# A change to a kernel

A Trainium2 kernel in raw Bass. Each change is traced through the code before it is run; then its result is given, and at the end why.

## The inputs

From the reference program:

~~~python
D_MODEL = 1024
BATCH = 1
SEQ = 512
DEPTH = 1
HGRN_HEADS = 4
HGRN_DK = 128
HGRN_DV = 128
HGRN_WIDTH = HGRN_HEADS * HGRN_DV
HGRN_CHUNK = 64
ATT_HEADS = 8
ATT_DH = 64
ATT_WIDTH = ATT_HEADS * ATT_DH
IDX_HEADS = 8
IDX_DIM = 64
TOPK_MAX = 256
Q_BLOCK = 128
N_BUCKETS = 32
MAX_DISTANCE = 128
MIX_WIDTH = HGRN_WIDTH + ATT_WIDTH
FFN_HIDDEN = -(-8 * D_MODEL // (3 * 256)) * 256
EPS = 1e-6
PROJ_SIZES = (HGRN_HEADS * HGRN_DK,
              HGRN_HEADS * HGRN_DK,
              HGRN_WIDTH,
              HGRN_WIDTH,
              ATT_WIDTH,
              ATT_WIDTH,
              ATT_WIDTH,
              IDX_HEADS * IDX_DIM,
              IDX_DIM,
              IDX_HEADS)
PROJ_TOTAL = sum(PROJ_SIZES)
PROJ_SPLITS = tuple(int(v) for v in np.cumsum(PROJ_SIZES)[:-1])
kernel_name = "hymba_hgrn2_dsa_sandwich_block"
_drawn_inputs = setup_inputs
def setup_inputs(seed: int = 0) -> dict:
    key = jax.random.key(seed)
    ks = jax.random.split(key, 14)
    f32 = jnp.float32
    n = lambda k, shape, s: jax.random.normal(k, shape, f32) * s
    return {
        "x": n(ks[0], (BATCH, SEQ, D_MODEL), 1.0),
        "w_in": n(ks[1], (DEPTH, D_MODEL, PROJ_TOTAL), D_MODEL ** -0.5),
        "lb_logits": n(ks[2], (DEPTH + 1, HGRN_HEADS * HGRN_DK), 0.5),
        "hgrn_gnorm": 1.0 + n(ks[3], (DEPTH, HGRN_DV), 0.1),
        "rel_bias": n(ks[4], (N_BUCKETS, ATT_HEADS), 0.5),
        "w_o": n(ks[5], (DEPTH, MIX_WIDTH, D_MODEL), MIX_WIDTH ** -0.5),
        "norm_pre_mix": 1.0 + n(ks[6], (DEPTH, D_MODEL), 0.1),
        "norm_post_mix": 1.0 + n(ks[7], (DEPTH, D_MODEL), 0.1),
        "norm_pre_ffn": 1.0 + n(ks[8], (DEPTH, D_MODEL), 0.1),
        "norm_post_ffn": 1.0 + n(ks[9], (DEPTH, D_MODEL), 0.1),
        "w_gate": n(ks[10], (DEPTH, D_MODEL, FFN_HIDDEN), D_MODEL ** -0.5),
        "w_up": n(ks[11], (DEPTH, D_MODEL, FFN_HIDDEN), D_MODEL ** -0.5),
        "w_down": n(ks[12], (DEPTH, FFN_HIDDEN, D_MODEL), FFN_HIDDEN ** -0.5),
    }
def setup_inputs(seed=0):
    import zlib
    import numpy as np
    out = dict(_drawn_inputs(seed))
    spreads = {}
    factors = {}
    for name, (base, spread) in spreads.items():
        noise = np.random.default_rng([zlib.crc32(name.encode()), seed]).standard_normal(out[name].shape)
        drawn = base * np.exp(spread * noise) if base else spread * noise
        out[name] = __import__('jax').numpy.asarray(drawn.astype(out[name].dtype))
    for name, factor in factors.items():
        out[name] = (out[name] * factor).astype(out[name].dtype)
    return out
~~~

## The kernel

This version passes the check below. Parts that the changes do not touch are left out, as marked.

~~~python
from contextlib import ExitStack
import numpy as np
import concourse.bass as bass
from concourse import mybir
P = 128
F32 = mybir.dt.float32
F32R = mybir.dt.float32r
U32 = mybir.dt.uint32
ALU = mybir.AluOpType
ACT = mybir.ActivationFunctionType
HEADS_A, DK = 4, 128
HEADS_B, DH = 8, 64
TOPK_MAX = 256
N_BUCKETS, MAX_DISTANCE = 32, 128
EPS = 1e-6
# ... lines 16 to 25 left out
def hymba_layer(nc, x, w_in, lb_logits, hgrn_gnorm, rel_bias, w_o, norm_pre_mix, norm_post_mix,
                norm_pre_ffn, norm_post_ffn, w_gate, w_up, w_down, onehot, out):
    _, S, D = x.shape
    F = w_gate.shape[2]
    TB = S // P
    KT = D // P
# ... lines 32 to 34 left out
    assert (S, D, W, TB, KT, FT, TOP) == (512, 1024, 512, 4, 8, 22, 128)
# ... lines 36 to 42 left out
    x2_d = nc.dram_tensor("x2_aside", [P, TB * D], F32, kind="Internal").ap()
# ... lines 44 to 89 left out
    with ExitStack() as ctx:
        def sb(name, shape, dt=F32):
            return ctx.enter_context(nc.sbuf_tensor(name, shape, dt))
        def sem(name):
            return ctx.enter_context(nc.semaphore(name))
        PS = ctx.enter_context(nc.psum_tensor("PS", [P, 8, 512], F32))
        with ExitStack() as low:
            hT_f = low.enter_context(nc.sbuf_tensor("hT_f", [P, 2 * KT * S], F32))
        hT_hi = sb("hT_hi", [P, KT, S], F32R)
        hT_lo = sb("hT_lo", [P, KT, S], F32R)
        with ExitStack() as low:
            W_f = low.enter_context(nc.sbuf_tensor("W_f", [P, 6, CH], F32))
        with ExitStack() as low:
            W_r = low.enter_context(nc.sbuf_tensor("W_r", [P, 6, CH], F32R))
        raw = sb("raw", [P, 2, CH])
        w_hi = sb("w_hi", [P, 2, CH], F32R)
        w_lo = sb("w_lo", [P, 2, CH], F32R)
        N1, N2 = FT * 2 * S, 7936
        low = ExitStack()
        A1 = low.enter_context(nc.sbuf_tensor("A1", [P, N1], F32))
        low.close()
        with ExitStack() as low:
            low.enter_context(nc.sbuf_tensor("A1_front", [P, 6144], F32))
            QK = low.enter_context(nc.sbuf_tensor("QK", [P, 3, HEADS_B, S], F32R))
        with ExitStack() as low:
            low.enter_context(nc.sbuf_tensor("A1_most", [P, 18432], F32))
            w_x = low.enter_context(nc.sbuf_tensor("w_x", [P, 2, CH], F32R))
        ff_lo = sb("ff_lo", [P, FT, S], F32R)
        s_w = sb("s_w", [P, 2 * S_HI], F32R)
        s_t = sb("s_t", [P, 4, 1024], F32R)
        with ExitStack() as low:
            A2_r = low.enter_context(nc.sbuf_tensor("A2_r", [P, N2], F32R))
        A2 = sb("A2", [P, N2])
        with ExitStack() as low:
            ah0 = low.enter_context(nc.sbuf_tensor("ah0", [P, 1024], F32R))
        ident = sb("ident", [P, P])
        lmask = sb("lmask", [P, len(LEVELS), 2, 64])
        mirror = sb("mirror", [P, P])
        M0 = sb("M0", [P, P])
        iw = sb("iw", [P, TB, HEADS_B])
        ss = sb("ss", [P, 40])
        ms = sb("ms", [P, 40])
        rstd = sb("rstd", [P, 40])
        mhalf = sb("mhalf", [P, 16])
        lbt = sb("lbt", [P, 2, HEADS_A])
        lbw = sb("lbw", [P, 6, HEADS_A])
        gn = sb("gn", [P, 1])
# ... lines 137 to 142 stand in the diff
        rs = sb("rs", [P, UNITS])
        def a1(o, n):
            return A1[:, o:o + n]
        QS, QX, KS = QK[:, 0], QK[:, 1], QK[:, 2]
        gT, ya, av = a1(0, 2048), a1(2048, 2048), a1(4096, 2048)
        ROW = 96
        gain_row, gain_in_last, pick_last, iwT = A1[ROW:ROW + 1, 4096:5120], A1[0:ROW + 1, 4096:5120], A1[0:ROW + 1, 6144:6144 + P], a1(5120, 512)
        V = a1(6144, 2048)
        Z = [a1(8192, 2048), a1(10240, 2048)]
        A = a1(19456, 2048)
        Vn = a1(21504, 1024).rearrange("p (m n) -> p m n", m=2)
        Sd = a1(12288, 2048).rearrange("p (c n) -> p c n", c=TB)
        Kn = a1(14336, 1536).rearrange("p (c n) -> p c n", c=TB - 1)
        St = a1(15872, 1536).rearrange("p (c n) -> p c n", c=TB - 1)
        xin = a1(18432, 4096).rearrange("p (t d) -> p t d", t=TB)
        rl = [a1(18432, 512), a1(18944, 512), a1(3072, 512)]
        DOT_BANK = (4, 5, 7)
        BM = [a1(18432, 512), a1(18944, 512), a1(3072, 512)]
        QK_BANK = (7, 1, 0)
        Pb = [a1(19456 + 512 * i, 512) for i in range(4)]
        PT = [a1(21504 + 512 * i, 512) for i in range(2)]
        yb = [a1(2048, 512), a1(2560, 512)]
        scr = [a1(6144 + 1024 * i, 1024) for i in range(TB)]
        qT, kT = A2[:, 0:2048], A2[:, 2048:4096]
        x2 = A2[:, 0:4096].rearrange("p (t d) -> p t d", t=TB)
        bT = A2[:, 4096:6144]
        DECAY = {1: bT}
        at = 2048
        for z in LEVELS[1:]:
            DECAY[z] = a1(at, 2048 // z)
            at += 2048 // z
        DECAY[P] = eB[:, :, :].rearrange("p h c -> p (h c)")
        oh_sb, tab, g_sb = A2[0:N_BUCKETS, 4096:4736], A2[0:N_BUCKETS, 4736:4744], A2[0:HEADS_B, 4768:5408]
        gain_mid = A2[:, 4096:6144].rearrange("p (a d) -> p a d", a=2)
        sig = [A2[:, 4096:4608], A2[:, 4608:5120]]
        mixed, shared = A2[:, 5120:5632], A2[:, 5632:5888]
        fraw = [a1(f * S, S) for f in range(FT)]
        xsum = a1(4096, 2048).rearrange("p (k t) -> p k t", k=KT)
        SC = {1: A2[:, 6144:6400], 2: A2[:, 6400:6784], 3: A2[:, 6784:7296]}
        gain_out = A2[:, 6144:7168]
        raw_ikw = A2[:, 7296:7296 + KT * IKW]
        Bh = A2[:, 0:4096].rearrange("p (h c) -> p h c", h=HEADS_B)
        T_HI = {1: s_t[:, 0, :], 2: s_t[:, 1, :], 3: w_lo[:, 1, 0:1024], 4: A2_r[:, 5888:6912]}
        T_LO = {1: s_t[:, 2, :], 2: s_t[:, 3, :], 3: w_lo[:, 1, 1024:2048], 4: A2_r[:, 6912:7936]}
        T_RAW = {1: a1(20480, 1024), 2: a1(21504, 1024), 3: a1(2048, 1024), 4: A2[:, 6912:7936]}
        RING = (0, 1, 4)
        SUMS = (3, 2)
        fin = hT_f[:, 0:4 * D].rearrange("p (s n) -> p s n", s=2)
        first_sum, third_sum = hT_f[:, 6144:7168], hT_f[:, 7168:8192]
        junk = a1(18432, 1024)
        junk_mid = a1(10240, 1024)
        s_x = [sem(f"x_landed{t}") for t in range(TB)]
        s_gin = sem("gain_in_landed")
        s_ones = sem("row_of_ones")
# ... lines 197 to 202 stand in the diff
        s_hi_half = sem("first_w_hi_half")
        s_lo_half = sem("first_w_lo_half")
        s_hi = sem("w_hi_ready")
        s_lo = sem("w_lo_ready")
        STACKED = [g for g in range(len(groups)) if groups[g][1] in ("iq", "ikw", "aq", "ak")]
        s_rows = sem("row_chunk_used")
        s_sq = sem("square_of_input")
        s_sqm = sem("square_of_row_block")
        s_sqh = sem("square_of_last_half")
        s_ss = sem("sumsq_ready")
        s_rs = sem("rstd_ready")
        s_pool = sem("pool_chain")
        s_dve = sem("dve_chain")
        s_const = sem("const_ready")
        s_hx = sem("h_ready")
        s_hps = sem("hT_psum")
        s_hhi = sem("hT_hi_ready")
        s_hlo = sem("hT_lo_ready")
        s_proj = sem("proj_done")
        s_ev = [sem(f"proj_evacuated{b}") for b in range(4)]
        s_sig = sem("silu_sigmoid_ready")
        s_lbm = sem("lb_max_sub")
        s_lbe = sem("lb_exp")
        s_gps = sem("bias_row_psum")
        s_gsb = sem("bias_row_sbuf")
        s_grow = sem("bias_row_stored")
        s_gst = sem("bias_rows_spread")
        s_far = sem("far_bias_landed")
        s_bh = sem("bias_tile_landed")
        s_bfar = sem("far_bias_spread")
        s_sth = sem("stack_hi_ready")
        s_iwp = sem("w_idx_psum")
        s_iws = sem("w_idx_ready")
        s_dot = sem("idx_dots")
        s_rl = sem("idx_relu")
        s_sc = sem("idx_score")
        s_fut = sem("score_causal")
        s_mask = sem("mask_ready")
        s_f = sem("forget_ready")
        s_T = sem("block_decay")
        s_adv = sem("level_reached")
        s_Z = sem("level_operands")
        s_lvl = sem("level_scores_psum")
        s_ma = sem("level_merged")
        s_vs = sem("odd_v_rows_stored")
# ... lines 248 to 338 left out
        def norm(kind, t):
            return NORMS.index((kind, t)) + 1
# ... lines 341 to 366 left out
        def ring_of(j):
            return j if j < J_IKW else j - 1
        def raw_view(j):
            if j == J_IKW:
                return raw_ikw.rearrange("p (k n) -> p k n", k=KT)
            return view(raw[:, ring_of(j) % 2, :], j)
        def raw_landed(eng, j):
            if j == J_IKW:
                eng.wait_ge(s_ikw, 16)
            else:
                eng.wait_ge(s_raw[ring_of(j) % 2], 16 * (ring_of(j) // 2 + 1))
# ... lines 378 to 436 left out
            return W_f[:, SUMS[n % 2], 0:1536].rearrange("p (i k c) -> p i k c", i=3, k=4)
        def sums_lo_of(n):
            return W_r[:, SUMS[n % 2], 0:1536].rearrange("p (i k c) -> p i k c", i=3, k=4)
        def sums_hi(n):
            return s_w[:, n % 2 * S_HI + CH:(n % 2 + 1) * S_HI].rearrange("p (i k c) -> p i k c", i=3, k=4)
        def raw3_landed(eng, n):
            eng.wait_ge(s_raw3[n % 3], 16 * (n // 3 + 1))
        def results_of(n):
            y, z, f = S_BANKS[n % 2]
            return PS[:, y:z + 1, 0:256], PS[:, f, :].rearrange("p (t n) -> p t n", t=2)
        def halves(t):
            return t.rearrange("p (t n) -> p t n", t=2)
        def view(t, j):
            kind = chunks[j][0]
            if kind == "ikw":
                return t[:, 0:KT * IKW].rearrange("p (k n) -> p k n", k=KT)
            return t.rearrange("p (k n) -> p k n", k={"wo": 2, "down": 2, "i": KT // 2, "av": KT // 2}.get(kind, KT))
        def upper(t, z, c=None):
            return t.rearrange("p (n u z) -> p n u z", u=2, z=z)
        def chunks_of(t, e):
            return t.rearrange("p (m e t) -> p m e t", e=2, t=P)[:, :, e, :]
        def in_row_order(t, e):
            return chunks_of(t, e)[:, :, ::-1] if e else chunks_of(t, e)
        def late(l):
            return Z[l % 2][:, 0:1024]
        def early(l):
            return Z[l % 2][:, 1024:2048]
        def early_rows(t, z, e):
            return chunks_of(t, e).rearrange("p m (n u z) -> p m n u z", u=2, z=z)[:, :, :, e, :]
        def rows_of(t, z, e):
            return t.rearrange("p (m n u z) -> p m n u z", m=HEADS_A * TB // 2, u=2, z=z)[:, :, :, e, :]
        ctx.enter_context(nc.allow_non_contiguous_dma(reason="lower bounds and group gains go one per partition"))
        block = ctx.enter_context(nc.Block())
        @block.sync
        def _(sp):
            for t in range(TB):
                if t == 2:
                    sp.dma_start(raw_view(0)[:, 0:4, :], raw_src(0)[:, 0:4, :]).then_inc(s_raw_half, 16)
                sp.dma_start(xin[:, t, :], x_d[t * P:(t + 1) * P, :]).then_inc(s_x[t], 16)
            sp.dma_start(raw_view(0)[:, 4:8, :], raw_src(0)[:, 4:8, :]).then_inc(s_raw[0], 16)
            sp.dma_start(lbt[:, :, :], lb_logits.rearrange("r (h p) -> p r h", p=P)).then_inc(s_small, 16)
            sp.dma_start(gn[:, :], hgrn_gnorm.rearrange("a p -> p a")).then_inc(s_small, 16)
            sp.dma_start(far[:, :], rel_bias[N_BUCKETS - 1, :].partition_broadcast(P)).then_inc(s_far, 16)
            for j in range(1, J_FF + 4):
                if j == J_IKW:
                    sp.dma_start(raw_view(j), raw_src(j)).then_inc(s_ikw, 16)
                    continue
                if ring_of(j) >= 2:
                    sp.wait_ge(s_lo, j - 2 if j - 2 <= J_IKW else j - 1)
                sp.dma_start(raw_view(j), raw_src(j)).then_inc(s_raw[ring_of(j) % 2], 16)
            for n, j in enumerate(range(J_FF + 4, J_DN)):
                if n < 2:
                    sp.wait_ge(s_lo, j - 1)
                elif n == 2:
                    sp.wait_ge(s_gu, 8)
                else:
                    sp.wait_ge(s_gu2, 2 * (n - 2))
                sp.dma_start(view(ring3(n), j), raw_src(j)).then_inc(s_raw3[n % 3], 16)
            for d, (kind, c) in enumerate(STEPS):
                if d == 0:
                    sp.wait_ge(s_gu2, 2 * (NS - 2))
                elif d < 3:
                    sp.wait_ge(s_prod, 3 * (NS - 2 + d))
                elif d == 3:
                    sp.wait_ge(s_gu2, 2 * NS)
                else:
                    steps_done(sp, d - 3)
                x, y = [wd[(2 * c + k) * P:(2 * c + k + 1) * P, :] for k in range(2)]
                if kind == "one":
                    sp.dma_start(step_raw(d)[:, 0:D], x).then_inc(s_dw[d % 4], 16)
                    sp.dma_start(step_raw(d)[:, D:D + 512], y[:, 512:D]).then_inc(s_dw[d % 4], 16)
                elif kind == "two":
                    sp.dma_start(step_raw(d)[:, 0:D], y).then_inc(s_dw[d % 4], 16)
                else:
                    sp.dma_start(view(step_raw(d), J_DN + c), raw_src(J_DN + c)).then_inc(s_dw[d % 4], 16)
            for t in range(TB):
                for half in range(2):
                    c = slice(half * 512, (half + 1) * 512)
                    sp.wait_ge(s_fin, 2 * t + half + 1)
                    sp.dma_start(out_d[t * P:(t + 1) * P, c], x2[:, t, c]).then_inc(s_out, 16)
            sp.wait_ge(s_out, 16 * 2 * TB)
        @block.gpsimd
        def _(pool):
            n_chain = [0]
            def link(ins):
                n_chain[0] += 1
                ins.then_inc(s_pool, 1)
                pool.wait_ge(s_pool, n_chain[0])
            def inv_of(col):
                pool.tensor_tensor(rstd[:, col:col + 1], ms[:, col:col + 1], mhalf[:, 0:1], ALU.pow).then_inc(s_rs, 1)
            def inv_root(col, n, width):
                link(pool.tensor_scalar(ms[:, col:col + n], ss[:, col:col + n], 1.0 / width, EPS, ALU.mult, ALU.add))
                pool.tensor_tensor(rstd[:, col:col + n], ms[:, col:col + n], mhalf[:, 0:n], ALU.pow).then_inc(s_rs, 1)
# ... lines 530 to 547 stand in the diff
                    v = lmask[:, l, e, :].rearrange("p (n z) -> p n z", z=z)
                    link(pool.affine_select(out=v, in_=v, compare_op=ALU.is_ge, fill=0.0, base=first,
                                            pattern=[[-2 * z, 64 // z], [0, z]], channel_multiplier=step))
                    link(pool.affine_select(out=v, in_=v, compare_op=ALU.is_ge, fill=0.0, base=z - 1 - first,
                                            pattern=[[2 * z, 64 // z], [0, z]], channel_multiplier=-step))
            link(pool.memset(mirror[:, :], 0.0))
            link(pool.affine_select(out=mirror[:, :], in_=mirror[:, :], compare_op=ALU.not_equal, fill=1.0, base=1 - P,
                                    pattern=[[1, P]], channel_multiplier=1))
            link(pool.memset(M0[:, :], 0.0))
            pool.affine_select(out=M0[:, :], in_=M0[:, :], compare_op=ALU.is_ge, fill=CLOSED, base=0,
                               pattern=[[-1, P]], channel_multiplier=1).then_inc(s_const, 1)
            pool.wait_ge(s_grow, 16)
            pool.dma_start(gscr, grow[:, S - NEAR:S + P].unsqueeze(1).to_broadcast([HEADS_B, P, NEAR + P])).then_inc(s_gst, 16)
            for b in (1, 2, 3):
                pool.wait_ge(s_sc, 8 * b)
                v = SC[b][:, b * P:(b + 1) * P]
                pool.affine_select(out=v, in_=v, compare_op=ALU.is_ge, fill=FUTURE, base=0,
                                   pattern=[[-1, P]], channel_multiplier=1).then_inc(s_fut, 1)
            pool.wait_ge(s_dot, DOTS)
            pool.memset(Sd[:, :, :], 0.0).then_inc(s_const, 1)
            pool.wait_ge(s_f, 1)
            for i, z in enumerate(LEVELS):
                halves = DECAY[z].rearrange("p (n u) -> p n u", u=2)
                pool.tensor_tensor(DECAY[2 * z].unsqueeze(2), halves[:, :, 0:1], halves[:, :, 1:2], ALU.mult).then_inc(s_T, 1)
                pool.wait_ge(s_T, i + 1)
            pool.wait_ge(s_vs, 16)
            pool.dma_start(vmir, vscr[:, ::-1, :]).then_inc(s_vm, 16)
            pool.wait_ge(s_vm, 16)
            pool.dma_start(V.rearrange("p (m e n) -> p m e n", e=2, n=W)[:, :, 1, :],
                           vmir.rearrange("m p n -> p m n")).then_inc(s_vr, 16)
            pool.wait_ge(s_gst, 16)
            pool.wait_ge(s_kt, TB - 1)
            for h in range(HEADS_B):
                pool.dma_start(Bh[:, h, S - NEAR:S], bass.AP(tensor=gscr.tensor, offset=h * P * (NEAR + P) + P - 1,
                                                             ap=[[NEAR + P - 1, P], [1, NEAR]])).then_inc(s_bh, 16)
            pool.wait_ge(s_far, 16)
            pool.tensor_copy(Bh[:, :, 0:S - NEAR], far[:, :].unsqueeze(2).to_broadcast([P, HEADS_B, S - NEAR])
                             ).then_inc(s_bfar, 1)
            pool.wait_ge(s_adv, 2)
            for a, gain in enumerate((norm_post_mix, norm_pre_ffn)):
                pool.dma_start(gain_mid[:, a, :], gain[0, :].partition_broadcast(P)).then_inc(s_mid, 16)
            pool.wait_ge(s_ss, norm("hgrn", 0))
            inv_root(16, 16, DK)
            pool.wait_ge(s_rs, norm("hgrn", 0))
            for h in range(HEADS_B):
                evacuated(pool, first_group["aq"] + h // 2)
                pool.tensor_copy(QX[0:DH, h, :], QS[DH:P, h, :].bitcast(F32)).then_inc(s_qx, 1)
                pool.wait_ge(s_qx, h + 1)
            pool.wait_ge(s_bh, 16 * HEADS_B)
            pool.wait_ge(s_bfar, 1)
            for u in range(UNITS):
                b, h = unit_order[u]
                n = (b + 1) * P
                if h == 0 and b:
                    pool.wait_ge(s_mask, b)
                if u == 2:
                    pool.wait_ge(s_yt, TB)
                if u >= 3:
                    pool.wait_ge(s_nm, u - 2)
                M = M0[:, :] if b == 0 else SC[b]
                pool.tensor_tensor(BM[u % 3][:, 0:n], M, Bh[:, h, (TB - 1 - b) * P:S], ALU.subtract).then_inc(s_bm, 1)
            pool.wait_ge(s_bm, UNITS)
            for t in range(TB):
                pool.dma_start(x2[:, t, :], x_d[t * P:(t + 1) * P, :]).then_inc(s_mid, 16)
            for k in range(TB):
                pool.wait_ge(s_ss, norm("mix", k))
                inv_of(4 + k)
                pool.wait_ge(s_ss, norm("ffn", k))
                inv_of(8 + k)
            pool.wait_ge(s_x2, TB)
            pool.dma_start(x2_d, A2[:, 0:TB * D]).then_inc(s_x2s, 16)
            pool.wait_ge(s_gu2, 2 * NS)
            pool.dma_start(gain_out, norm_post_ffn[0, :].partition_broadcast(P)).then_inc(s_go, 16)
            pool.wait_ge(s_x2s, 16)
            steps_done(pool, NB)
            pool.dma_start(A2[:, 0:TB * D], x2_d).then_inc(s_x2r, 16)
            for t in range(TB):
                pool.wait_ge(s_ss, norm("out", t))
                inv_of(12 + t)
        @block.scalar
        def _(act):
            def split(j):
                raw_landed(act, j)
                slot_free(act, j)
                act.activation(w_split(j)[0], raw_view(j), ACT.Copy).then_inc(s_hi, 1)
            def turn_hi(n, banks, t):
                act.wait_ge(s_hps, n + 1)
                act.activation(hT_hi[:, :, t * P:(t + 1) * P],
# ... lines 636 to 648 stand in the diff
            square_in(0)
            square_in(1)
            act.wait_ge(s_gps, 1)
            act.activation(g_sb[:, 0:S], PS[0:HEADS_B, 0, :], ACT.Copy)
            act.activation(g_sb[:, S:S + P], PS[0:HEADS_B, 1, 0:P], ACT.Copy).then_inc(s_gsb, 1)
            turn_hi(0, TURN_BANK[0], 0)
            turn_hi(1, TURN_BANK[1], 1)
            square_in(2)
            square_in(3)
            split_first_rest()
            turn_hi(2, TURN_BANK[2], 2)
            turn_hi(3, TURN_BANK[3], 3)
            split(1)
            act.wait_ge(s_lbm, 1)
            act.activation(lbw[:, 1:3, :], lbt[:, :, :], ACT.Exp).then_inc(s_lbe, 1)
            act.wait_ge(s_gsb, 1)
            act.dma_start(grow, g_sb).then_inc(s_grow, 16)
            def evac(g, heads=(0, 1)):
                j, kind, c, m = groups[g]
                act.wait_ge(s_proj, g + 1)
                ps = PS[:, g % 4, :]
                done = s_ev[g % 4]
                h = 2 * c + m
                if kind in ("iq", "aq"):
                    if kind == "aq":
                        act.wait_ge(s_o, TB)
                    for e in range(2):
                        scale = -DH ** -0.5 if kind == "aq" else 1.0
                        act.activation(QS[0:DH, 2 * h + e, :], ps[e * DH:(e + 1) * DH, :], ACT.Copy, scale=scale)
                        act.activation(QX[DH:P, 2 * h + e, :], ps[e * DH:(e + 1) * DH, :], ACT.Copy,
                                       scale=scale).then_inc(s_sth, 1)
                elif kind == "ak":
                    for e in heads:
                        act.activation(KS[0:DH, 2 * h + e, :], ps[e * DH:(e + 1) * DH, :], ACT.Copy).then_inc(s_sth, 1)
                elif kind == "ikw":
                    act.wait_ge(s_hx, TB)
                    act.activation(KS[0:DH, 0, :], ps[0:DH, :], ACT.Copy)
                    act.activation(iwT[DH:IKW, :], ps[DH:IKW, :], ACT.Copy).then_inc(s_sth, 2)
                elif kind == "f":
                    if g == first_group["f"]:
                        act.wait_ge(s_grow, 16)
                    act.activation(hb(kT, h), ps, ACT.Sigmoid).then_inc(done, 1)
                elif kind in ("q", "g"):
                    act.activation(hb(qT if kind == "q" else gT, h), ps, ACT.Sigmoid).then_inc(s_sig, 1)
                elif kind == "i":
# ... lines 694 to 723 left out
            def attend(i):
                if i in COPY_FIRST:
                    turned_to_sbuf(act, i - TURN_LAG, lambda o, p: act.activation(o, p, ACT.Copy))
                if i < UNITS:
# ... lines 728 to 730 left out
                    act.activation(Pb[i % 4][:, 0:n], Pb[i % 4][:, 0:n], ACT.Exp, bias=nm[:, i:i + 1], scale=-1.0,
# ... lines 732 to 739 left out
            for g, (j, kind, c, m) in enumerate(groups):
# ... lines 741 to 772 left out
                if g in (G_YNORM + 1, G_YNORM + 2):
                    act.wait_ge(s_rs, norm("hgrn", 0))
                    for i in range(8 * (g - G_YNORM - 1), 8 * (g - G_YNORM)):
                        o = act.activation(ya[:, i * DK:(i + 1) * DK], ya[:, i * DK:(i + 1) * DK], ACT.Copy,
                                           scale=rstd[:, 16 + i:17 + i])
                    o.then_inc(s_yn, 1)
                if g == G_YNORM:
                    act.wait_ge(s_ya, TB)
                    for i in range(16):
# ... lines 782 to 784 left out
                        o = act.activation(junk[:, i % 8 * DK:(i % 8 + 1) * DK], ya[:, i * DK:(i + 1) * DK],
                                           ACT.Square, accum_out=ss[:, 16 + i:17 + i])
                    o.then_inc(s_ss, 1)
# ... lines 788 to 795 left out
            def mean_square(out, src, col):
                if n_squares[0]:
                    act.wait_ge(s_sqm, n_squares[0])
                act.activation(out, src, ACT.Square, accum_out=ss[:, col:col + 1]).then_inc(s_sqm, 1)
                n_squares[0] += 1
                act.wait_ge(s_sqm, n_squares[0])
                act.activation(ms[:, col:col + 1], ss[:, col:col + 1], ACT.Copy, scale=1.0 / D, bias=EPS).then_inc(s_ss, 1)
# ... lines 803 to 835 left out
            def pass_on(n, step):
                y, z, f = S_BANKS[n % 2]
                to, of, scale = ((PS[:, f, 256:512], PS[:, y, 0:256], -1.0), (PS[:, f, 0:256], PS[:, f, 256:512], 1.0),
                                 (PS[:, z, 0:256], PS[:, f, 256:512], -1.0))[step]
                act.wait_ge(s_prod, 3 * n + step + 1)
                act.activation(to, of, ACT.Copy, scale=scale).then_inc(s_seed, 1)
# ... lines 842 to 902 left out
                pass_on(n, 0)
                if n + 1 < NS:
                    sums_to_hi(n + 1)
                else:
                    columns_of_step_hi(0)
                if n % 2:
                    act.wait_ge(s_cut, n)
                    act.wait_ge(s_gu2, 2 * n)
                    if n > 1:
                        act.wait_ge(s_fr, n + 3)
                    act.activation(halves(sig[0]), results_of(n - 1)[0], ACT.Sigmoid).then_inc(s_fs, 1)
                    act.activation(sig[1], mixed, ACT.Sigmoid).then_inc(s_fs, 1)
                pass_on(n, 1)
                if n + 1 < NS:
                    if n:
                        act.wait_ge(s_gu2, 2 * n)
                    last_hi(n + 1)
                act.wait_ge(s_p7, n + 1)
                if n:
                    act.wait_ge(s_cut, n)
                act.activation(shared, PS[:, S_BANKS[n % 2][0], 256:512], ACT.Copy).then_inc(s_p7s, 1)
            columns_of_step_hi(1)
            pass_on(NS - 1, 2)
            rows_of_step_hi(1)
            for d in range(2, ND):
                if d <= MID:
                    rows_of_step_hi(d)
                    columns_of_step_hi(d)
                else:
                    columns_of_step_hi(d)
                    rows_of_step_hi(d)
                if d == MID + 1:
                    act.wait_ge(s_acc, 1)
                    for t in range(2):
                        act.activation(first_sum[:, 512 * t:512 * (t + 1)], PS[:, 2 * t, :], ACT.Copy).then_inc(s_u, 1)
                    for t in range(2):
                        act.wait_ge(s_join, 3 + t)
                        act.activation(third_sum[:, 512 * t:512 * (t + 1)], PS[:, 4 + 2 * t, :], ACT.Copy).then_inc(s_u, 1)
            for t in range(TB - 1):
                act.wait_ge(s_dn, t + 1)
                mean_square(fin[:, t % 2, 0:D], PS[:, 2 * t:2 * t + 2, :].rearrange("p a n -> p (a n)"), 12 + t)
            t = TB - 1
            for half in range(2):
                act.wait_ge(s_dn, t + half + 1)
                act.activation(fin[:, t % 2, half * 512:(half + 1) * 512], PS[:, 2 * t + half, :], ACT.Square,
# ... lines 948 to 957 stand in the diff
            def link(ins):
                n_chain[0] += 1
                ins.then_inc(s_dve, 1)
                dve.wait_ge(s_dve, n_chain[0])
            def split(j):
                dve.wait_ge(s_hi, j + 1)
                hi, lo = w_split(j)
                dve.tensor_tensor(lo, raw_view(j), hi.bitcast(F32), ALU.subtract).then_inc(s_lo, 1)
            def turn_lo(n, banks, t):
                dve.wait_ge(s_hhi, n + 1)
                dve.tensor_tensor(hT_lo[:, :, t * P:(t + 1) * P],
# ... lines 969 to 974 stand in the diff
            def split_first_half_hi():
                dve.wait_ge(s_raw_half, 16)
                dve.tensor_copy(w_split(0)[0][:, 0:4, :], raw_view(0)[:, 0:4, :]).then_inc(s_hi_half, 1)
            def split_first_rest_lo():
                dve.wait_ge(s_hi, 1)
# ... lines 980 to 985 stand in the diff
            gain_in = PS[:, 2:4, :].rearrange("p a n -> p (a n)")
            dve.wait_ge(s_gps0, 1)
            scale_in(0)
            scale_in(1)
            split_first_half_hi()
            turn_lo(0, TURN_BANK[0], 0)
            turn_lo(1, TURN_BANK[1], 1)
            scale_in(2)
            scale_in(3)
            split_first_rest_lo()
            turn_lo(2, TURN_BANK[2], 2)
            turn_lo(3, TURN_BANK[3], 3)
            dve.wait_ge(s_small, 32)
            link(dve.tensor_tensor(lbw[:, 0, :], lbt[:, 0, :], lbt[:, 1, :], ALU.max))
            for r in range(2):
                o = dve.tensor_tensor(lbt[:, r, :], lbt[:, r, :], lbw[:, 0, :], ALU.subtract)
            o.then_inc(s_lbm, 1)
            split(1)
            dve.wait_ge(s_lbe, 1)
            link(dve.tensor_tensor(lbw[:, 3, :], lbw[:, 1, :], lbw[:, 2, :], ALU.add))
            link(dve.reciprocal(lbw[:, 3, :], lbw[:, 3, :]))
            link(dve.tensor_tensor(lbw[:, 4, :], lbw[:, 1, :], lbw[:, 3, :], ALU.mult))
            link(dve.tensor_scalar(lbw[:, 5, :], lbw[:, 4, :], -1.0, 1.0, ALU.mult, ALU.add))
            def silu_mul(g):
                j, kind, c, m = groups[g]
                n_sig = g - first_group["q"] if kind == "q" else g - first_group["g"] + 4
                dve.wait_ge(s_sig, n_sig + 1)
                dst = hb(qT if kind == "q" else gT, 2 * c + m)
                dve.tensor_tensor(dst, PS[:, g % 4, :], dst, ALU.mult).then_inc(s_ev[g % 4], 1)
            def topk_round(r):
                b, k = r // 16 + 1, r % 16
                if k == 0:
                    dve.wait_ge(s_fut, b)
                link(dve.max(top8[:, :], SC[b]))
                link(dve.match_replace(SC[b], top8[:, :], SC[b], TAKEN))
                if k == 15:
                    dve.tensor_scalar(SC[b], SC[b], 0.5 * (FUTURE + TAKEN), CLOSED, ALU.is_gt,
                                      ALU.mult).then_inc(s_mask, 1)
            rounds = iter(range(48))
            def topk_share(g):
                if g < G_L0 - 1 or G_KEYS <= g <= G_YNORM:
                    return (1, 2) if last_of_chunk(g) else (2, 1)
                return (1, 0) if g < G_L0 + 3 else (1, 1)
            def topk_rounds(n):
# ... lines 1030 to 1070 left out
            def stack_lo(g, heads=(0, 1)):
# ... lines 1072 to 1075 left out
                scale = -DH ** -0.5 if kind == "aq" else 1.0
                for e in heads[:1] if kind == "ikw" else heads:
# ... lines 1078 to 1084 left out
                    for t in outs[:1] if kind == "aq" else outs:
                        o = dve.scalar_tensor_tensor(out=t, in0=p, scalar=scale, in1=hi, op0=ALU.mult,
# ... lines 1087 to 1127 left out
            def y_norm_b(b):
                u = slice(8 * b, 8 * b + 8)
                dve.wait_ge(s_ex, ended(b))
                link(dve.reciprocal(rs[:, u], sm[:, u]))
# ... lines 1132 to 1230 left out
            def add_mix(k):
                dve.wait_ge(s_ss, norm("mix", k))
                link(dve.tensor_tensor(scr[k], PS[:, 2 * k:2 * k + 2, :].rearrange("p a n -> p (a n)"),
                                       gain_mid[:, 0, :], ALU.mult))
                dve.wait_ge(s_rs, norm("mix", k))
                dve.scalar_tensor_tensor(out=x2[:, k, :], in0=scr[k], scalar=rstd[:, 4 + k:5 + k],
                                         in1=x2[:, k, :], op0=ALU.mult, op1=ALU.add).then_inc(s_x2, 1)
            def norm_x2(k):
                dve.wait_ge(s_rs, norm("ffn", k))
                dve.wait_ge(s_x2, k + 1)
                dve.scalar_tensor_tensor(out=scr[k], in0=x2[:, k, :], scalar=rstd[:, 8 + k:9 + k],
# ... lines 1242 to 1440 left out
            for t in range(TB):
                o = fin[:, t % 2, D:2 * D]
                if t < TB - 1:
                    dve.wait_ge(s_ss, norm("out", t))
                    link(dve.tensor_tensor(o, PS[:, 2 * t:2 * t + 2, :].rearrange("p a n -> p (a n)"), gain_out,
                                           ALU.mult))
                else:
                    for half in range(2):
                        c = slice(half * 512, (half + 1) * 512)
                        dve.wait_ge(s_sqh, 2 * half + 1)
                        link(dve.tensor_tensor(o[:, c], PS[:, 2 * t + half, :], gain_out[:, c], ALU.mult))
                dve.wait_ge(s_rs, norm("out", t))
                for half in range(2):
                    c = slice(half * 512, (half + 1) * 512)
                    dve.scalar_tensor_tensor(out=x2[:, t, c], in0=o[:, c], scalar=rstd[:, 12 + t:13 + t],
                                             in1=x2[:, t, c], op0=ALU.mult, op1=ALU.add).then_inc(s_fin, 1)
        @block.tensor
        def _(pe):
# ... lines 1459 to 1544 left out
                    o.then_inc(s_kt, 1)
            def chunk_states():
                for g in range(4):
                    evacuated(pe, first_group["i"] + g)
                pe.wait_ge(s_vr, 16)
                pe.wait_ge(s_kts, TB - 1)
                for c in range(TB - 1):
                    for h in range(HEADS_A):
                        o = pe.matmul(PS[:, 4 + c, h * P:(h + 1) * P], Kn[:, c, h * P:(h + 1) * P],
                                      V[:, c * W + h * DK:c * W + (h + 1) * DK], start=True, stop=True)
                    o.then_inc(s_kv, 1)
            def recurrence_out():
                pe.wait_ge(s_ma, 2 * len(LEVELS) + TB)
                for c in range(TB):
                    if c == 0:
                        pe.wait_ge(s_st0, 1)
                    else:
                        pe.wait_ge(s_st, min(c, TB - 2))
                    for h in range(HEADS_A):
                        o = pe.matmul(PS[:, 4 + c, h * P:(h + 1) * P], Sd[:, c, h * P:(h + 1) * P],
                                      V[:, c * W + h * DK:c * W + (h + 1) * DK], start=True, stop=(c == 0))
                        if c:
                            o = pe.matmul(PS[:, 4 + c, h * P:(h + 1) * P], hb(A, h)[:, c * P:(c + 1) * P],
                                          St[:, c - 1, h * P:(h + 1) * P], start=False, stop=True)
                    o.then_inc(s_o, 1)
            def turn_y():
                pe.wait_ge(s_yn, 2)
                for t in range(TB):
                    for h in range(HEADS_A):
                        o = pe.transpose(PS[:, 4 + t, h * P:(h + 1) * P],
                                         ya[:, t * W + h * DK:t * W + (h + 1) * DK], ident[:, :])
                    o.then_inc(s_yt, 1)
            def keep_busy(bank, n):
                for _ in range(n):
                    pe.transpose(PS[:, bank, 0:P], ident[:, :], ident[:, :])
            def turn_in(t):
                pe.wait_ge(s_hx, t + 1)
                turn(xin[:, t, :], TURN_BANK[t])
            pe.wait_ge(s_const, 1)
            keep_busy(1, 4)
            pe.wait_ge(s_ones, 1)
            pe.wait_ge(s_gin, 16)
            for half in range(2):
                o = pe.matmul(PS[:, 2 + half, :], pick_last, gain_in_last[:, half * 512:(half + 1) * 512], start=True, stop=True)
            o.then_inc(s_gps0, 1)
# ... lines 1590 to 1596 stand in the diff
            keep_busy(1, 8)
            def first_rows(half, m, w, x):
                for k in range(4 * half, 4 * half + 4):
                    pe.matmul(PS[:, m, 0:S // 2], w[:, k, m * P:(m + 1) * P], x[:, k, 0:S // 2],
                              start=(half == 0 and x is hT_hi and w is first_hi and k == 0),
                              stop=(half == 1 and x is hT_lo and k == KT - 1))
            first_hi, first_lo = w_split(0)
            pe.wait_ge(s_hi_half, 1)
            pe.wait_ge(s_hhi, 2)
            for m in range(2):
                first_rows(0, m, first_hi, hT_hi)
            pe.wait_ge(s_lo_half, 1)
            for m in range(2):
                first_rows(0, m, first_lo, hT_hi)
            pe.wait_ge(s_hlo, 2)
            for m in range(2):
                first_rows(0, m, first_hi, hT_lo)
            turn_in(2)
            pe.wait_ge(s_hi, 1)
            first_rows(1, 0, first_hi, hT_hi)
            turn_in(3)
            first_rows(1, 1, first_hi, hT_hi)
            pe.wait_ge(s_lo, 1)
            for m in range(2):
                first_rows(1, m, first_lo, hT_hi)
            for m in range(2):
                first_rows(1, m, first_hi, hT_lo)
            pe.wait_ge(s_hlo, TB)
            for m in range(2):
                feature_group(w_split(0), m, P, m, S // 2, S, s_proj)
            def turn_y_b(b):
                pe.wait_ge(s_yb, b + 1)
                if b >= 1:
                    pe.wait_ge(s_ylo, b)
                for k in range(4):
                    o = pe.transpose(PS[:, 6, k * P:(k + 1) * P], yb[b % 2][:, k * P:(k + 1) * P], ident[:, :])
                o.then_inc(s_ybt, 1)
            def attend(i):
                if i < UNITS:
                    b, h = unit_order[i]
                    if i == 0:
                        pe.wait_ge(s_yg, TB)
                    if b == 0:
                        evacuated(pe, first_group["aq"] + h // 2)
                        if h == HEADS_B - 2:
# ... lines 1642 to 1870 left out
_INS = ['x', 'w_in', 'lb_logits', 'hgrn_gnorm', 'rel_bias', 'w_o', 'norm_pre_mix', 'norm_post_mix',
        'norm_pre_ffn', 'norm_post_ffn', 'w_gate', 'w_up', 'w_down']
_OUTS = [((1, 512, 1024), 'float32')]
def kernel(**inputs):
# ... lines 1875 to 1884 left out
    onehot = bucket_onehot(inputs["x"].shape[1])
    arrays["onehot_dram"] = onehot
    args.append(nc.dram_tensor("onehot_dram", onehot.shape, _mybir.dt.from_np(onehot.dtype),
# ... lines 1888 to 1895 left out
~~~

## The check

Each version is built for the chip and then run in the instruction-level simulator with its race detector on. The run must end, and the outputs must be finite and agree with the reference within bounds. A version can fail by a data race, a semaphore race, a deadlock, NaN or inf, wrong values, a read of memory that it has not written, or a refusal by the build. The simulator fills memory that was never written with NaN and refuses most reads of bytes that still belong to an earlier tile.

## Change 1, to the kernel above

~~~diff
--- before.py
+++ after.py
@@ -137,6 +137,7 @@
         eB = sb("eB", [P, HEADS_A, TB])
         top8 = sb("top8", [P, 8])
         far = sb("far", [P, HEADS_B])
+        epsilon = ms[:, 32:33]
         nm = sb("nm", [P, UNITS])
         sm = sb("sm", [P, UNITS])
         al0 = sb("al0", [P, 512], F32R)
@@ -197,6 +198,7 @@
         s_gps0 = sem("gain_in_psum")
         s_small = sem("small_landed")
         s_tab = sem("bias_table_landed")
+        s_eps = sem("epsilon_set")
         s_raw = [sem(f"raw_landed{i}") for i in range(2)]
         s_ikw = sem("ikw_raw_landed")
         s_raw_half = sem("first_w_half_landed")
@@ -530,18 +532,10 @@
             link(pool.memset(ident[:, :], 0.0))
             pool.affine_select(out=ident[:, :], in_=ident[:, :], compare_op=ALU.not_equal, fill=1.0, base=0,
                                pattern=[[-1, P]], channel_multiplier=1).then_inc(s_const, 1)
-            pool.dma_start(tab, rel_bias).then_inc(s_tab, 16)
-            pool.dma_start(oh_sb, onehot).then_inc(s_tab, 16)
             link(pool.memset(mhalf[:, :], -0.5))
-            for t in range(2):
-                pool.wait_ge(s_ss, norm("in", t))
-                inv_of(t)
             pool.wait_ge(s_hi_half, 1)
             pool.tensor_tensor(w_split(0)[1][:, 0:4, :], raw_view(0)[:, 0:4, :], w_split(0)[0][:, 0:4, :].bitcast(F32),
                                ALU.subtract).then_inc(s_lo_half, 1)
-            for t in range(2, TB):
-                pool.wait_ge(s_ss, norm("in", t))
-                inv_of(t)
             link(pool.memset(lmask[:, :, :, :], 1.0))
             for l, z in enumerate(LEVELS):
                 for e, (first, step) in enumerate(((0, 1), (P - 1, -1))):
@@ -636,13 +630,17 @@
                                PS[:, banks:banks + 2, :].rearrange("p a (k t) -> p (a k) t", t=P),
                                ACT.Copy).then_inc(s_hhi, 1)
             act.dma_start(gain_row, norm_pre_mix).then_inc(s_gin, 16)
+            act.dma_start(oh_sb, onehot).then_inc(s_tab, 16)
+            act.dma_start(tab, rel_bias).then_inc(s_tab, 16)
             def square_in(t):
                 act.wait_ge(s_x[t], 16)
                 if t:
                     act.wait_ge(s_sq, t)
                 act.activation(ya[:, 0:D], xin[:, t, :], ACT.Square, accum_out=ss[:, t:t + 1]).then_inc(s_sq, 1)
                 act.wait_ge(s_sq, t + 1)
-                act.activation(ms[:, t:t + 1], ss[:, t:t + 1], ACT.Copy, scale=1.0 / D, bias=EPS).then_inc(s_ss, 1)
+                if t == 0:
+                    act.wait_ge(s_eps, 1)
+                act.activation(ms[:, t:t + 1], ss[:, t:t + 1], ACT.Sqrt, scale=1.0 / D, bias=epsilon).then_inc(s_ss, 1)
             def split_first_rest():
                 raw_landed(act, 0)
                 act.activation(w_split(0)[0][:, 4:8, :], raw_view(0)[:, 4:8, :], ACT.Copy).then_inc(s_hi, 1)
@@ -948,10 +946,10 @@
                                accum_out=ss[:, 32 + half:33 + half]).then_inc(s_sqh, 1)
                 act.wait_ge(s_sqh, 2 * half + 1)
                 if half == 0:
-                    act.activation(ms[:, 32:33], ss[:, 32:33], ACT.Copy, scale=1.0 / D, bias=EPS).then_inc(s_sqh, 1)
+                    act.activation(ms[:, 34:35], ss[:, 32:33], ACT.Copy, scale=1.0 / D, bias=EPS).then_inc(s_sqh, 1)
                 else:
                     act.activation(ms[:, 12 + t:13 + t], ss[:, 33:34], ACT.Identity, scale=1.0 / D,
-                                   bias=ms[:, 32:33]).then_inc(s_ss, 1)
+                                   bias=ms[:, 34:35]).then_inc(s_ss, 1)
         @block.vector
         def _(dve):
             n_chain = [0]
@@ -969,6 +967,8 @@
                                   PS[:, banks:banks + 2, :].rearrange("p a (k t) -> p (a k) t", t=P),
                                   hT_hi[:, :, t * P:(t + 1) * P].bitcast(F32), ALU.subtract).then_inc(s_hlo, 1)
             def scale_in(t):
+                dve.wait_ge(s_ss, norm("in", t))
+                dve.reciprocal(rstd[:, t:t + 1], ms[:, t:t + 1]).then_inc(s_rs, 1)
                 dve.wait_ge(s_rs, norm("in", t))
                 dve.scalar_tensor_tensor(out=xin[:, t, :], in0=xin[:, t, :], scalar=rstd[:, t:t + 1], in1=gain_in,
                                          op0=ALU.mult, op1=ALU.mult).then_inc(s_hx, 1)
@@ -980,6 +980,7 @@
                 hi, lo = w_split(0)
                 dve.tensor_tensor(lo[:, 4:8, :], raw_view(0)[:, 4:8, :], hi[:, 4:8, :].bitcast(F32),
                                   ALU.subtract).then_inc(s_lo, 1)
+            dve.memset(epsilon, EPS).then_inc(s_eps, 1)
             dve.memset(gain_in_last[0:ROW, :], 0.0)
             dve.memset(pick_last[0:ROW, :], 0.0)
             dve.memset(pick_last[ROW:ROW + 1, :], 1.0).then_inc(s_ones, 1)
@@ -1590,7 +1591,7 @@
             pe.wait_ge(s_tab, 32)
             pe.matmul(PS[0:HEADS_B, 0, :], tab, oh_sb[:, 0:S], start=True, stop=True)
             pe.matmul(PS[0:HEADS_B, 1, 0:P], tab, oh_sb[:, S:S + P], start=True, stop=True).then_inc(s_gps, 1)
-            keep_busy(7, 4)
+            keep_busy(7, 2)
             turn_in(0)
             turn_in(1)
             pe.wait_ge(s_gsb, 1)
~~~

### Trace

1. The diff in order.
- `epsilon = ms[:, 32:33]` names a column of `ms` [P, 40]; the semaphore `s_eps` is new.
- Pool loses both DMAs into `tab` and `oh_sb`, and both loops of `wait_ge(s_ss, ...)` plus `inv_of(t)` for t = 0..3. Its subtract into `w_split(0)[1][:, 0:4, :]` stays.
- ScalarE issues those two DMAs on `s_tab`. `square_in` writes a `Sqrt` into `ms` with bias `epsilon`, after `s_eps`.
- The final half-row statistic moves from `ms` column 32 to 34.
- VectorE `scale_in` waits on `s_ss`, takes a reciprocal into `rstd[:, t]` and increments `s_rs`. It also sets `epsilon` by memset.
- PE: `keep_busy(7, 4)` becomes `keep_busy(7, 2)`.

2. Who writes `epsilon` before its first read? `dve.memset(epsilon, EPS).then_inc(s_eps, 1)` precedes the other early memsets and waits on nothing printed. `act.wait_ge(s_eps, 1)` stands before the t = 0 `Sqrt`; t = 1..3 follow on the same queue. Pool's `inv_root(16, 16, DK)` writes `ms` columns 16..31, and the printed norms use columns 0..15, so 32 is not touched. `ms` is allocated above the new name, and [P, 1] fp32 is a legal bias operand.

3. Values: `Sqrt(ss / D + EPS)` followed by `reciprocal` is the old power of -0.5. "ScalarE: Activation LUTs" of the Trainium skill gives a measured sqrt error of at most 58 ULP over [1,2), which is small here. It also says the back end places the table loads. No division by zero arises, since EPS is positive.

4. Same-engine read-after-write on VectorE: `dve.reciprocal(...)` increments `s_rs`, then `wait_ge(s_rs, norm("in", t))` waits for 1, 2, 3, 4 in turn. The Vector page of the Trainium skill warns that such a read needs a semaphore; this wait supplies it. ScalarE's write of `ms[:, t]` is covered by `s_ss`, and its read of `xin[:, t, :]` by the preceding `s_sq` wait.

5. Can a Pool increment of `s_rs` meet a VectorE wait? Pool's first remaining one, for the hgrn norm, follows `wait_ge(s_ss, norm("hgrn", 0))`. ScalarE makes that count after `wait_ge(s_ya, TB)`, on results that need all of `s_hx`, hence all four reciprocals. The counts stay separate.

6. `s_tab`: two ScalarE DMAs add 32, and PE waits for 32 before its matmuls. The targets are `A2[0:32, 4096:4736]` and `A2[0:32, 4736:4744]`; `g_sb` starts at 4768. Both are issued before `act.wait_ge(s_gps, 1)`, so no cycle forms. The last norm: half 0 brings `s_sqh` to 1, then 2 for column 34; half 1 waits for 3 before using it as bias. Both close.

7. Deadlock: VectorE sets `s_eps` and `s_ones` first. ScalarE squares 0 and 1, VectorE scales them, PE turns them, ScalarE and VectorE evacuate, then blocks 2 and 3 follow. Nothing waits backwards. The shorter `keep_busy` only removes PE transposes in bank 7.

8. The removed Pool block carried ordering. Before the change, Pool's queue was: wait `s_hi_half`, subtract reading `raw_view(0)[:, 0:4, :]`, then `inv_of(2)` and `inv_of(3)` raising `s_rs` to 3 and 4. VectorE's `scale_in(2)` waited for `s_rs` 3, so it stood behind the subtract in Pool's order. Does anything else tie that read to reuse of the raw buffer?

9. SP reuse: for `ring_of(j) >= 2`, `sp.wait_ge(s_lo, j - 2 if j - 2 <= J_IKW else j - 1)`. The value of `J_IKW` is left out. With `J_IKW` above 2, j = 2 would wait for zero and overwrite chunk 0 at once, contradicting a passing version; 1 and 2 both fit. With either, j = 3 has `ring_of(3)` = 2, slot 0, and waits for `s_lo` >= 1. The DMA then writes `raw[:, 0, :]`, the bytes Pool reads for its first-half subtract (k = 0..3).

10. What makes `s_lo` reach 1? `split_first_rest_lo` on VectorE subtracts k = 4..7 and increments `s_lo`. It waits for `s_hi` 1, made by ScalarE's `split_first_rest`. Ahead of that on ScalarE are `square_in(0..3)`, the `s_gps` wait and `turn_hi(0)`, `turn_hi(1)`. Those need PE's `turn_in(0)` and `turn_in(1)`, both before PE's `wait_ge(s_lo_half, 1)`. Ahead of it on VectorE are `scale_in(0..3)`, `split_first_half_hi` and `turn_lo(0..1)`, which now wait only on ScalarE, PE and VectorE itself. No edge comes from Pool's subtract.

11. Does `s_lo_half` reach SP by another path? Its printed waiter is PE, ahead of the first-low matmuls and `turn_in(2)`. VectorE reaches `turn_lo(2, ...)` only after `split_first_rest_lo`, so that path comes after `s_lo` = 1. SP's j = 1 and j = 2 loads give no wait on Pool or PE either. Thus VectorE can publish `s_lo` = 1 and SP can overwrite slot 0 while Pool still reads it. The write of `w_lo` itself remains protected by PE's `s_lo_half` wait.

12. Pool's other early work, `lmask`, `mirror` and `M0`, is in its own buffers, and `mhalf` is still set before later `inv_of` calls. These add no fault.

13. Weighing: the numeric change, `epsilon` and both semaphore counts hold. The lost Pool-to-VectorE edge leaves chunk 0's first raw half read by Pool and rewritten by SP's j = 3 DMA with nothing between them. Timing may usually favour Pool, but a race detector judges ordering. The forecast is a data race on `raw` slot 0.

Verdict before the run: it fails with a data race (chance of passing: 10 in 100).

### Result

The version failed with a data race.

~~~text
RaceCondition: Single-core race (core 0)
WRITE(raw) without proper synchronization with prior op READ(raw) which is Pool instruction #9, but this WRITE is only synchronized with Pool instructions through #7. The current op is SDMA packets on HWDGE queue of SP (qSPDynamicHW) engines 0,1,2,3,4,5,6,7,8,9,10,11,12,13,14,15 (#11 on engine 0).
Prior Instruction I-216 :  PL TensorTensor wait:S[first_w_hi_half]>=1 out=[dt.float32r@w_lo_set:[[4096, 128], [1, 1024]]] in=[dt.float32@raw_set:[[4096, 128], [1, 1024]], dt.float32@w_hi_set:[[4096, 128], [1, 1024]]] op=AluOpType.subtract  update:S[first_w_lo_half]++1
Current Instruction I-64 :  SP DMACopy wait:S[w_lo_ready]>=1 out=[dt.float32@raw_set:[[4096, 128], [256, 8], [1, 256]]] in=[dt.float32@in_w_in_dram_set+512:[[4168, 128], [533504, 8], [1, 256]]] queue=qSPDynamicHW mode=Copy oob_is_err=True cce_op=AluOpType.bypass single_packet=False ant_dge_precooked=True  update:S[raw_landed0]+=16
~~~

## Trying a fix

Step 9, with steps 10 and 11, found this fault. I-216 is Pool's subtract (#9) reading `raw_view(0)[:, 0:4, :]`; I-64 is SP's reload of slot 0, which waits only for `w_lo_ready` >= 1. SP must also wait for `first_w_lo_half`.

~~~diff
--- before.py
+++ after.py
@@ -486,4 +486,6 @@
                 if ring_of(j) >= 2:
                     sp.wait_ge(s_lo, j - 2 if j - 2 <= J_IKW else j - 1)
+                if ring_of(j) == 2:
+                    sp.wait_ge(s_lo_half, 1)
                 sp.dma_start(raw_view(j), raw_src(j)).then_inc(s_raw[ring_of(j) % 2], 16)
             for n, j in enumerate(range(J_FF + 4, J_DN)):
~~~

The first reuse of slot 0 now follows both subtracts that read chunk 0: VectorE's through `s_lo` and Pool's through `s_lo_half`. The semaphore is raised once and never reset, and Pool's subtract needs only `s_hi_half`, whose chunk half SP loaded earlier, so no cycle forms. Pool's read of `w_hi` is likely covered by PE, which waits for `s_lo_half` before the matmuls that raise `s_proj`. A second ordering carried by the removed Pool block, in left-out lines, remains the risk. Chance of passing: 86 in 100.

The patched version passed the check.

The run confirms that the added wait closes the reported race and that no second fault shows under the check; the patched version was not run on a chip. The patch cures the fault. It holds SP's loads from j = 3 on until Pool's subtract is done. The cause's "SP must also wait" is too strong: a wait for `s_lo_half` in VectorE's `split_first_rest_lo` would also order the reload. The `w_hi` remark is a guess.

## Why change 1 failed

Each reader of a reused slot must be ordered before the rewrite; the rule comes from the message and the code. Before the change, Pool raised `s_rs` for blocks 2 and 3 after its subtract, and `scale_in(2)` and `scale_in(3)` waited for those counts ahead of `split_first_rest_lo`, so `s_lo` implied the subtract.

On a chip. No semaphore holds the DMA back until Pool's read is done, so a chip is exposed too. Late Pool cores would subtract from chunk 3 data. How often that timing occurs is not run.

The trace in hindsight. The forecast was right. Steps 8 to 11 decided it: step 8 found the lost Pool edge, step 9 the j = 3 load at `s_lo` >= 1, and steps 10 and 11 ruled out another path.

One detail of step 10 does not hold: `split_first_half_hi` also waits on `s_raw_half`, which an SP DMA signals, so VectorE does not wait only on ScalarE, PE and itself. That wait brings no edge from Pool's subtract, so the conclusion stands. Step 9 inferred the left-out `J_IKW` from the passing version; 1 and 2 both give slot 0 and a wait of 1, and the message prints that wait as `w_lo_ready` >= 1.

Step 5 rested partly on left-out lines, namely those that signal `s_ya`, and step 4's counts 1 to 4 rest on the left-out `NORMS`. The patched version passed with the `epsilon`, `s_tab`, `s_rs` and column 34 edits unchanged, which settles those doubts under the check only.

To carry over. When work moves off a queue, list what its later semaphore increments implied about earlier instructions there. Then check every ring-slot reuse whose wait counts only one of several readers, here `s_lo` without `s_lo_half`. Such a wait is enough where that count also implies the other reads, as it did before the change.
